# A change to a kernel

A Trainium2 kernel in raw Bass. Each change is traced through the code before it is run; then its result is given, and at the end why.

## The inputs

From the reference program:

~~~python
D_MODEL = 1024
BATCH = 1
SEQ = 256
DEPTH = 2
CHUNK = 64
HEAD_DIM = 64
ROT_DIM = HEAD_DIM // 4
ROPE_THETA = 500000.0
N_HEADS_A = 6
N_HEADS_B = 5
N_HEADS_C = 5
WIDTH_A = N_HEADS_A * HEAD_DIM
WIDTH_B = N_HEADS_B * HEAD_DIM
WIDTH_C = N_HEADS_C * HEAD_DIM
MIX_WIDTH = WIDTH_A + WIDTH_B + WIDTH_C
IDX_HEADS = 8
IDX_DIM = 64
TOPK_MAX = 256
PREV_CHUNKS = 8
BAND = (PREV_CHUNKS + 1) * CHUNK
REL_CLIP = 128
Q_BLOCK = 128
N_BRANCH = 3
FFN_HIDDEN = -(-8 * D_MODEL // (3 * 256)) * 256
RMS_EPS = 1e-6
FORGET_BIAS_LO = 2.0
FORGET_BIAS_HI = 6.0
SPLIT_SIZES = (WIDTH_A, WIDTH_A, WIDTH_A, IDX_HEADS * IDX_DIM, IDX_DIM, IDX_HEADS,
               3 * WIDTH_B, 3 * WIDTH_C, N_HEADS_C, N_BRANCH * D_MODEL)
IN_WIDTH = sum(SPLIT_SIZES)
N_MIXERS = 2
MOBA_HEADS = 16
MOBA_BLOCK = 256
MOBA_TOPK = 3
MOBA_Q_CHUNK = 32
DIL_GROUPS = ((128, 1), (512, 4), (2048, 16))
DIL_HEADS_PER_GROUP = 4
DIL_HEADS = DIL_HEADS_PER_GROUP * len(DIL_GROUPS)
DIL_BLOCK = 128
def setup_inputs(seed=0):
    out = dict(first_inputs(seed))
    for name, value in second_inputs(seed + 1).items():
        if name != "x":
            out[name + "_2"] = value
    return out
def setup_inputs(seed=0):
    import zlib
    import numpy as np
    out = dict(_drawn_inputs(seed))
    spreads = {}
    factors = {'ada_b': 3.32, 'norm1_g': 3.155}
    for name, (base, spread) in spreads.items():
        noise = np.random.default_rng([zlib.crc32(name.encode()), seed]).standard_normal(out[name].shape)
        drawn = base * np.exp(spread * noise) if base else spread * noise
        out[name] = __import__('jax').numpy.asarray(drawn.astype(out[name].dtype))
    for name, factor in factors.items():
        out[name] = (out[name] * factor).astype(out[name].dtype)
    return out
~~~

## The kernel

This version passes the check below. Parts that the changes do not touch are left out, as marked.

~~~python
from contextlib import ExitStack
import numpy as np
import concourse.bass as bass
from concourse import mybir
F32 = mybir.dt.float32
F32R = mybir.dt.float32r
I32 = mybir.dt.int32
ALU = mybir.AluOpType
ACT = mybir.ActivationFunctionType
AX_X = mybir.AxisListType.X
P = 128
S = 256
NT = S // P
D = 1024
KT = D // P
CW = 512
DEPTH = 2
DH = 64
CHUNK = 64
HA, HB, HC, HI = 6, 5, 5, 8
FFN = 2816
DFF = 4096
REL = 128
# ... lines 24 to 27 left out
RMS_EPS, LN_EPS = 1e-6, 1e-5
# ... lines 29 to 48 left out
def proj_pieces(j):
    out = []
    for a, b, d in zip(PROJ_SRC, PROJ_SRC[1:], PROJ_DST):
# ... lines 52 to 57 left out
        else:
            out.append([lo - j * CW, d, hi - lo])
    return out
NR = 5
NG, NC = 6, 3
ADA_HOME = (("gates",) * 8 + ("masks",) * 4, ("masks",) * 6 + ("gates",) * 4 + ("masks",) * 2)
NH = 5
NV = 5
UNIT_K = 2
SPLIT = 4
def constants():
# ... lines 69 to 74 left out
    parts.append(("tri", np.where(P + p <= np.arange(3 * P)[None, :], 1 / SCALE, 0.0)))
    rot = DH // 4
    inv = np.float32(500000.0) ** (-np.arange(0, rot, 2, dtype=np.float32) / np.float32(rot))
    parts.append(("inv", np.tile(inv.astype(np.float32)[None], (P, 1))))
    inv2 = (1.0 / (np.float32(10000.0) ** (np.arange(0, DH, 2, dtype=np.float32) / np.float32(DH)))).astype(np.float32)
    for t in range(NT):
        ang = ((t * P + p).astype(np.float32) * inv2[None]).astype(np.float32).astype(np.float64)
        parts.append((f"cc{t}", np.concatenate([np.cos(ang), np.cos(ang)], 1)))
        parts.append((f"ss{t}", np.concatenate([-np.sin(ang), np.sin(ang)], 1)))
    parts.append(("eps", np.tile(np.array([[RMS_EPS, LN_EPS]]), (P, 1))))
    for g, (window, dil) in enumerate(DIL):
        parts.append((f"dil{g}", np.where((d >= 0) & (d <= window) & (d % dil == 0), 0.0, NEG)))
# ... lines 87 to 90 left out
    return np.concatenate([a for _, a in parts], 1).astype(np.float32), at
# ... lines 92 to 101 left out
def plan():
    chunks, stream = [], []
    count = {"w": 0, "ada": 0, "vec": 0}
    pair = [0]
    def chunk(key, src, row0, ktiles, col0, ncols, steps=None):
        c = dict(key=key, kind="gemm", pair=pair[0] % 2, ncols=ncols, units=[])
        pair[0] += 1
        for k0 in range(0, ktiles, UNIT_K):
            n = min(UNIT_K, ktiles - k0)
            u = dict(kind="w", index=count["w"], n=n, ncols=ncols, src=(src, row0 + k0 * P, n, col0, ncols))
            u["tiles"] = [[(k0 + i, i)] for i in range(n)] if steps is None else steps[k0 // UNIT_K]
            count["w"] += 1
            c["units"].append(u)
        chunks.append(c)
        return c
    def vec(name, src, col0, ncols=CW):
        v = dict(kind="vec", index=count["vec"], name=name, src=(src, col0, ncols), ncols=ncols)
        count["vec"] += 1
        return v
    def ada(l, c):
        units = []
        for i in range(KT // UNIT_K):
            units.append(dict(kind="ada", index=count["ada"], l=l, c=c, i=i))
            count["ada"] += 1
        return dict(key=("ada", l, c), kind="ada", units=units)
    def ada_vecs(l, c):
        vs = [vec(("ada_b", l, c), ("ada_b", l), c * CW)]
        if c in (2, 3):
            vs.append(vec(("norm1_g", l, c - 2), ("norm1_g", l), (c - 2) * CW))
        if c in (8, 9):
            vs.append(vec(("norm2_g", l, c - 8), ("norm2_g", l), (c - 8) * CW))
        return vs
    def put(c, vec_args=None):
        stream.extend(c["units"][:-1])
        if vec_args:
            stream.append(vec(*vec_args))
        stream.append(c["units"][-1])
    def phase(parts, adas, summed=True, lead=0, tail=0):
        units = [(l, c, n) for l, c in adas for n in range(KT // UNIT_K)]
        made = {}
        total = sum(-(-args[3] // UNIT_K) for _, args in parts) - lead - tail
        seen = sent = 0
        for vec_args, args in parts:
            done = []
            c = chunk(*args)
            for n, u in enumerate(c["units"]):
                if vec_args and n == len(c["units"]) - 1:
                    stream.append(vec(*vec_args))
                stream.append(u)
                seen += 1
                while sent * total < (seen - lead) * len(units) and sent < len(units):
                    l, a, i = units[sent]
                    if i == 0:
                        made[l, a] = ada(l, a)
                    last_ = i == KT // UNIT_K - 1
                    if last_ and summed:
                        stream.extend(ada_vecs(l, a))
                    stream.append(made[l, a]["units"][i])
                    if last_:
                        done.append(made[l, a])
                    sent += 1
            if summed:
                chunks.extend(done)
        return list(made.values())
    for c in (2, 3, 0):
        a = ada(0, c)
        chunks.append(a)
        stream.extend(a["units"])
        stream.extend(ada_vecs(0, c))
    last_shift = ada(0, 1)
    chunks.append(last_shift)
    for l in range(DEPTH):
        start = len(stream)
        parts = []
        for j in range(N_PROJ):
            n = min(CW, PROJ_W - j * CW)
            parts.append(((("b_in", l, j), ("b_in", l), j * CW, n), (("proj", l, j), ("w_in", l), 0, KT, j * CW, n)))
        phase(parts, [(l, c) for c in ((4, 5, 6, 7), (6, 7, 8, 9))[l]], lead=(SPLIT, 6)[l])
        if l == 0:
            at = [n for n in range(start, len(stream)) if stream[n]["kind"] == "w"][1] + 1
            stream[at:at] = last_shift["units"] + ada_vecs(0, 1)
        parts = []
        for j in range(N_GATE):
            parts.append(((("b_gate", l, j), ("b_in", l), GATE + j * CW), (("gate", l, j), ("w_in", l), 0, KT, GATE + j * CW, CW)))
# ... lines 186 to 204 stand in the diff
            n = min(CW, FFN - j * CW)
            parts.append((None, (("ffg", l, j), ("w_ffn_in", l), 0, KT, j * CW, n)))
            parts.append((None, (("ffu", l, j), ("w_ffn_in", l), 0, KT, FFN + j * CW, n)))
        if l + 1 < DEPTH:
            parts.append((None, (("ffo", l, 0), ("w_ffn_out", l), 0, FFN // P, 0, CW)))
            phase(parts, [(l, 10), (l, 11)] + [(l + 1, c) for c in range(6)], lead=SPLIT, tail=3)
        else:
            phase(parts, [(l, 10), (l, 11)], lead=SPLIT, tail=8)
        for cc in range(1 if l + 1 < DEPTH else 0, D // CW):
            put(chunk(("ffo", l, cc), ("w_ffn_out", l), 0, FFN // P, cc * CW, CW))
    stream.extend(vec(("final_g", h), ("final_g",), h * CW) for h in range(2))
    for i in range(2):
        heads = (MOBA_H, DIL_H)[i]
        w = 3 * heads * DH
        for j in range(-(-w // CW)):
            n = min(CW, w - j * CW)
            put(chunk(("qkv", i, j), (("moba_w_qkv", "dil_w_qkv")[i],), 0, KT, j * CW, n))
        for cc in range(2):
            put(chunk(("wo", i, cc), (("moba_w_o", "dil_w_o")[i],), 0, heads * DH // P, cc * CW, CW))
        stream.extend(vec((v, i, h), (v, i), h * CW) for h in range(2) for v in ("ln_mix_g", "ln_mix_b"))
        for j in range(DFF // CW):
            put(chunk(("mi", i, j), ("mlp_w_in", i), 0, KT, j * CW, CW))
        for cc in range(2):
            put(chunk(("mo", i, cc), ("mlp_w_out", i), 0, DFF // P, cc * CW, CW))
        stream.extend(vec((v, i, h), (v, i), h * CW) for h in range(2) for v in ("ln_mlp_g", "ln_mlp_b"))
    for n, v in enumerate(v for v in stream if v["kind"] == "vec"):
        v["index"] = n
    for kind in ("ada", "w"):
        for n, u in enumerate(u for u in stream if u["kind"] == kind):
            u["index"] = n
    last = {}
    for c in chunks:
        place = c["pair"] if c["kind"] == "gemm" else ("ada", c["key"][2] % 2)
        c["before"] = last.get(place)
        last[place] = c["key"]
    return chunks, stream
def heads_one():
    out = [dict(kind="I", h=h, q=QI + h * DH, k=KI) for h in range(HI)]
    out += [dict(kind="B", h=h, q=QB + h * DH, k=KB + h * DH, v=VB + h * DH, o=(HA + h) * DH) for h in range(HB)]
    out += [dict(kind="C", h=h, q=QC + h * DH, k=KC + h * DH, v=VC + h * DH, o=(HA + HB + h) * DH) for h in range(HC)]
    out += [dict(kind="A", h=h, q=QA + h * DH, k=KA + h * DH, v=VA + h * DH, o=h * DH) for h in range(HA)]
    return out
def heads_two(i):
    n = (MOBA_H, DIL_H)[i]
    kind = "MD"[i]
    return [dict(kind=kind, h=h, q=h * DH, k=(n + h) * DH, v=(2 * n + h) * DH, o=h * DH) for h in range(n)]
def build(nc, dram, out, cat, book):
    with ExitStack() as ctx:
        program(nc, ctx, dram, out, cat, book)
def program(nc, ctx, dram, out, cat, book):
    chunks, stream = plan()
    by_key = {c["key"]: c for c in chunks}
    vec_of = {i["name"]: i for i in stream if i["kind"] == "vec"}
    ring = [i for i in stream if i["kind"] != "vec"]
    w_ring = [i for i in ring if i["kind"] == "w"]
    for n, i in enumerate(w_ring):
        i["slot"], i["turn"] = n % NR, n // NR
        i["evicts"] = w_ring[n - NR] if n >= NR else None
    ada_ring = [i for i in ring if i["kind"] == "ada"]
    for home, size in (("gates", NG), ("masks", NC)):
        last_in = {}
        mine = [i for i in ada_ring if ADA_HOME[i["l"]][i["c"]] == home]
        for n, i in enumerate(mine):
            i["home"], i["slot"], i["turn"] = home, n % size, n // size
            i["evicts"] = last_in.get(n % size)
            last_in[n % size] = i
    plan_at = [-(-nc.sbuf_base // 64) * 64]
    top = []
    def place(name, shape, dt=F32, at=None):
        size = int(np.prod(shape[1:])) * 4
        offset = plan_at[0] if at is None else at
        if at is None:
            plan_at[0] += -(-size // 32) * 32
        top.append(offset + size)
        t = nc.alloc_sbuf_tensor_at(name, list(shape), dt, offset=offset)
        return t, offset
    X, _ = place("x_rows", [P, NT, D])
    O, _ = place("o_rows", [P, NT, D])
    HT, _ = place("turned", [P, KT + 1, 2, S], F32R)
    RAW, _ = place("raw_units", [P, NR, UNIT_K, CW])
    HI_, _ = place("hi_units", [P, NH, UNIT_K, CW], F32R)
    LO, _ = place("lo_units", [P, NH, UNIT_K, CW], F32R)
    VEC, _ = place("row_vectors", [P, NV, CW])
    PROJ, union = place("proj_rows", [P, NT, PROJ_W])
    GATES, gates_at = place("gate_rows", [P, NT, 3 * D])
    ADA_G, _ = place("ada_units", [P, NG, UNIT_K, CW], at=gates_at)
    AT, _ = place("turned_wide", [P, DFF // P, 2, S], F32R, at=union)
    TG, _ = place("ffn_tanh", [P, 2, NT, CW], at=union + FFN // P * 2 * S * 4)
    RT, _ = place("mlp_relu", [P, 2, NT, CW], at=union + DFF // P * 2 * S * 4)
# ... lines 294 to 306 left out
    QKV, _ = place("qkv_rows", [P, NT, 3 * D], at=union)
    RTMP, _ = place("rotary_tmp", [P, 2, CW], at=union + DFF // P * 2 * S * 4)
    QKV_END = union + NT * 3 * D * 4
    QKT2, _ = place("qk_turned_2", [P, 3, 2 * S], at=QKV_END)
    PT2, _ = place("probs_turned_2", [P, 3, 3 * P], at=QKV_END + 3 * 2 * S * 4)
    plan_at[0] = -(-max(top) // 64) * 64
    SM, _ = place("scores", [P, 3, 3 * P])
    PT, pt_at = place("probs_turned", [P, 2, 3 * P])
    MB, _ = place("bias_masks", [P, HB, S])
    CM, cm_at = place("forget_masks", [P, HC, 3 * P])
    ADA_M, _ = place("ada_units_2", [P, NC, UNIT_K, CW], at=pt_at)
    assert pt_at + NC * UNIT_K * CW * 4 <= cm_at + HC * 3 * P * 4
    n_const = cat["eps"][1]
    CON, _ = place("constants", [P, n_const])
    DILM, _ = place("dilated_masks", [P, 3, S], at=cm_at)
    SMALL, _ = place("small", [P, 420])
    SQ = SM[:, :, :].rearrange("p a b -> p (a b)")[:, 0:NT * CW].rearrange("p (t n) -> p t n", t=NT)
    POS, _ = place("positions_int", [P, NT], I32)
    RB, _ = place("rel_rows", [DEPTH * HB, 2 * REL + 1], at=cm_at)
    RE, _ = place("rel_extended", [DEPTH * HB, 3 * P], at=cm_at + 2048)
# ... lines 327 to 336 left out
    COND, CT = small(KT), small(KT)
    POSF, ANG, KR, RED, COS, SIN = (small(NT), *(small(NT * 8) for _ in range(5)))
    MAX8 = small(16)
    ZN, ZA, ZE, ZU, ZL, ZD, LF, F8 = (small(NT * HC) for _ in range(8))
    MX, NM, RS, RR = (small(48) for _ in range(4))
# ... lines 342 to 395 left out
    def vec_ready(e, name):
        v = vec_of[name]
        e.wait_ge(vec_in[v["index"] % NV], 16 * (v["index"] // NV + 1))
        return VEC[:, v["index"] % NV, 0:v["ncols"]]
    vectors = [i for i in stream if i["kind"] == "vec"]
# ... lines 401 to 409 left out
    def _(sp):
# ... lines 411 to 413 left out
        for item in stream:
            if item["kind"] == "vec":
                n = item["index"]
# ... lines 417 to 425 left out
            if old is not None and old["kind"] == "w":
                sp.wait_ge(lo_ready.sem, lo_ready.at((old["index"], old["n"] - 1)))
            elif old is not None:
                sp.wait_ge(ada_used.sem, ada_used.at(old["index"]))
            if item["kind"] == "ada":
# ... lines 431 to 436 left out
                if ada_seen == KT:
# ... lines 438 to 440 left out
            else:
                src, row0, n, col0, ncols = item["src"]
                a = tile_rows(src)[row0:row0 + n * P, col0:col0 + ncols].rearrange("(k p) n -> p k n", p=P)
                key = item["index"]
# ... lines 445 to 457 left out
    def _(pool):
        for u in (i for i in ring if i["kind"] == "w"):
            s, n, w = u["index"] % NH, u["n"], u["ncols"]
            pool.wait_ge(hi_ready.sem, hi_ready.at(u["index"]))
            for b in range(n):
                pool.tensor_tensor(LO[:, s, b, 0:w], RAW[:, u["slot"], b, 0:w], HI_[:, s, b, 0:w].bitcast(F32),
                                   ALU.subtract).then_inc(lo_ready.sem, lo_ready.mark((u["index"], b)))
    @block.tensor
    def _(pe):
        todo = [c for c in chunks]
        def pair_free(c):
            if c["before"][0] == "mi":
                pe.wait_ge(act_side.sem, act_side.at(("relu", *c["before"][1:])))
            else:
                pe.wait_ge(drained.sem, drained.at(c["before"]))
        def unit(c, i, A, tiles=range(NT)):
            u = c["units"][i]
            if i == 0 and tiles[0] == 0 and c["before"] is not None:
                pair_free(c)
            s, w = u["index"] % NH, u["ncols"]
            nt = [(a, b) for tile in u["tiles"] for a, b in tile]
            for t in tiles:
                for m, (a, b) in enumerate(nt):
                    if t == tiles[0]:
                        pe.wait_ge(lo_ready.sem, lo_ready.at((u["index"], b)))
                    xs = A[:, a, :, t * P:(t + 1) * P]
                    passes = ((0, HI_), (0, LO), (1, HI_))
                    for q, (part, W) in enumerate(passes):
                        ins = pe.matmul(BANK[2 * c["pair"] + t][:, 0:w], xs[:, part, :], W[:, s, b, 0:w],
                                        start=(i == 0 and m == 0 and q == 0),
                                        stop=(i == len(c["units"]) - 1 and m == len(nt) - 1 and q == 2))
            if tiles[-1] == NT - 1:
                ins.then_inc(unit_used.sem, unit_used.mark(u["index"]))
            elif i == len(c["units"]) - 1:
                ins.then_inc(product.sem, product.mark(("first tile", c["key"])))
        def ending(A):
            c = todo.pop(0)
            n = len(c["units"])
            for i in range(n - SPLIT):
                unit(c, i, A)
            for t in range(NT):
                for i in range(max(0, n - SPLIT), n):
                    unit(c, i, A, (t,))
# ... lines 501 to 510 left out
        def beginning(tag, src, ready, A):
            c = todo.pop(0)
            assert len(c["units"]) == SPLIT
            turn_tile(tag, src, 0, ready)
            turn_tile(tag, src, 1, ready)
            for i in range(SPLIT):
                pe.wait_ge(turned_lo.sem, turned_lo.at((tag, "tile", i // 2)))
                unit(c, i, A, (0,))
                if i >= 2:
                    turn_tile(tag, src, i, ready)
            for i in range(SPLIT):
                pe.wait_ge(turned_lo.sem, turned_lo.at((tag, "tile", 2 + i // 2)))
                unit(c, i, A, (1,))
        def ada_sum(c):
            _, l, n = c["key"]
            if c["before"] is not None:
                pair_free(c)
            pe.wait_ge(ada_used.sem, ada_used.at(c["units"][-1]["index"]))
            pe.matmul(BANK[SB_[n % 2]][:, :], con("ones"), MOD[:, n * CW:(n + 1) * CW],
                      start=True, stop=True).then_inc(product.sem, product.mark(c["key"]))
        def gemms(A, n=None, until=None):
            while todo and (todo[0]["key"][0] in until or todo[0]["kind"] == "ada"):
# ... lines 533 to 535 left out
                else:
                    for i in range(len(c["units"])):
                        unit(c, i, A)
        def turn(tag, src, groups, n, ready, ntiles=KT):
# ... lines 540 to 552 left out
        def turn_and_start(tag, src, ready, A, ntiles=KT, turned_before=0, between=None):
            n_groups = -(-ntiles // 2)
            c = todo.pop(0)
            for n in range(n_groups + 1):
# ... lines 557 to 560 left out
                if n:
                    pe.wait_ge(turned_lo.sem, turned_lo.at((tag, n - 1)))
                    unit(c, n - 1, A)
        def wide(tag, n, name):
# ... lines 565 to 567 left out
            for i in range(len(c["units"])):
# ... lines 569 to 631 left out
        for l in range(DEPTH):
# ... lines 633 to 661 left out
            def branch(cc, b):
                assert todo[0]["key"] == ("branch", l, cc, b)
                c = todo.pop(0)
                for i in range(len(c["units"])):
# ... lines 666 to 676 left out
            branch(0, "B")
            pe.wait_ge(turned_lo.sem, turned_lo.at((tag, 0)))
            branch(0, "A")
# ... lines 680 to 683 left out
            branch(1, "B")
            branch(1, "A")
# ... lines 686 to 690 left out
            for j in range(n_ff):
                if j < n_ff:
                    for what in ("ffg", "ffu"):
                        if (what, j) != ("ffg", 0):
                            c = todo.pop(0)
                            assert c["key"] == (what, l, j)
                            for i in range(len(c["units"])):
# ... lines 698 to 702 left out
        for i in range(2):
# ... lines 704 to 717 left out
            for j in range(DFF // CW):
                if j:
                    c = todo.pop(0)
                    for u in range(len(c["units"])):
# ... lines 722 to 725 left out
    last_unit = {c["key"]: c["units"][-1]["index"] for c in chunks if c["kind"] == "gemm"}
# ... lines 727 to 740 left out
    def _(act):
        w_units = [i for i in ring if i["kind"] == "w"]
        done = [0]
        def prep(upto):
            while done[0] < min(upto, len(w_units)):
                u = w_units[done[0]]
                s, n, w = u["index"] % NH, u["n"], u["ncols"]
                raw_ready(act, u)
                if u["index"] >= NH:
                    act.wait_ge(unit_used.sem, unit_used.at(u["index"] - NH))
                act.activation(HI_[:, s, 0:n, 0:w], RAW[:, u["slot"], 0:n, 0:w], ACT.Copy)\
                    .then_inc(hi_ready.sem, hi_ready.mark(u["index"]))
                done[0] += 1
        def prep_chunk(key, ahead=NH):
            prep(last_unit[key] + 1 + ahead)
        def turn_hi(tag, A, ntiles=KT, order=None, part=slice(None)):
            for m, g in list(enumerate(order or range(-(-ntiles // 2))))[part]:
                n = min(2, ntiles - 2 * g)
                act.wait_ge(turned.sem, turned.at((tag, g)))
                act.activation(A[:, 2 * g:2 * g + n, 0, :], BANK[(TQ, TP)[m % 2]][:, 0:n * S].rearrange("p (k s) -> p k s", k=n),
# ... lines 761 to 766 left out
        def turn_hi_tile(tag, A, n):
            t, half = n // 2, n % 2
            act.wait_ge(turned.sem, turned.at((tag, "tile", n)))
            act.activation(A[:, 4 * half:4 * half + 4, 0, t * P:(t + 1) * P],
# ... lines 771 to 787 left out
        def across_norm(key, tag, event, next_tag):
            m = min(SPLIT, len(by_key[key]["units"]))
# ... lines 790 to 862 left out
        for l in range(DEPTH):
# ... lines 864 to 870 left out
            for j in range(N_PROJ):
                prep_chunk(("proj", l, j))
                if (l, j) == (1, 0):
                    act.wait_ge(ada_used.sem, ada_used.at(by_key["ada", 1, 5]["units"][-1]["index"]))
                    bias_rows(1)
            first = by_key[("gate", l, 0)]["units"][0]["index"]
# ... lines 877 to 895 left out
            for cc in range(2):
                for b in "CBA":
                    prep_chunk(("branch", l, cc, b), 3)
                    if (cc, b) == (1, "C"):
                        turn_hi(("y", l), AT, part=slice(0, 2))
            turn_hi(("y", l), AT, part=slice(2, 4))
            prep_chunk(("wout", l, 0))
            squares(("n2", l), 0, (rows, ("x", ("mid1", l), 0)))
            across_norm(("wout", l, 1), ("n2", l), ("mid1", l), ("n2", l))
# ... lines 905 to 917 left out
            first = by_key[("ffo", l, 0)]["units"][0]["index"]
# ... lines 919 to 924 left out
        for i in range(2):
# ... lines 926 to 946 left out
            first = by_key[("mo", i, 0)]["units"][0]["index"]
# ... lines 948 to 952 left out
    def _(dve):
# ... lines 954 to 965 left out
        for n, i in enumerate(ring):
            if i["kind"] == "w":
                pos_in_stream[i["index"]] = n
        ada_units = [(n, i) for n, i in enumerate(ring) if i["kind"] == "ada"]
# ... lines 970 to 973 left out
        def may_begin(l, c):
            earlier = [key for key in ada_order[:ada_order.index(("ada", l, c))] if key[2] % 2 == c % 2]
            return not earlier or earlier[-1] in ada_drained
        def ada_upto(n):
            while ada_done[0] < len(ada_units) and ada_units[ada_done[0]][0] < n:
                _, u = ada_units[ada_done[0]]
                if u["i"] == 0:
                    if not may_begin(u["l"], u["c"]):
                        return
                ada_done[0] += 1
                cols = slice(u["c"] * CW, (u["c"] + 1) * CW)
                dve.wait_ge(ada_in[u["home"]][u["slot"]], 16 * (u["turn"] + 1))
                raw = ada_raw(u)
                partial = BANK[SB_[u["c"] % 2]][:, :]
                for k in range(UNIT_K):
                    kt = u["i"] * UNIT_K + k
                    if kt == 0:
                        link(v.tensor_scalar(partial, raw[:, k, :], COND[:, kt:kt + 1], None, ALU.mult))
                        continue
                    total = MOD[:, cols] if kt == KT - 1 else partial
                    ins = v.scalar_tensor_tensor(total, raw[:, k, :], COND[:, kt:kt + 1], partial, ALU.mult, ALU.add)
                    if k < UNIT_K - 1:
                        link(ins)
                tell(ins, ada_used, u["index"])
        def ada_drain(key):
            _, l, c = key
# ... lines 1000 to 1002 left out
            ada_drained.append(key)
            name = {2: "norm1_g", 3: "norm1_g", 8: "norm2_g", 9: "norm2_g"}.get(c)
# ... lines 1005 to 1011 left out
        def before(key):
            i = order.index(key)
            nxt = next((c for c in chunks[i + 1:] if c["kind"] == "gemm"), None)
            if nxt is not None:
                ada_upto(pos_in_stream[min(nxt["units"][-1]["index"] + 1, len(pos_in_stream) - 1)])
        def after(key):
            i = order.index(key) + 1
            while i < len(order) and order[i][0] == "ada":
                ada_upto(1 + max(n for n, u in ada_units if (u["l"], u["c"]) == order[i][1:]))
                ada_drain(order[i])
                i += 1
        def turn_lo(tag, A, ntiles=KT, order=None, part=slice(None)):
            for m, g in list(enumerate(order or range(-(-ntiles // 2))))[part]:
                n = min(2, ntiles - 2 * g)
                dve.wait_ge(turned_hi.sem, turned_hi.at((tag, g)))
                tell(v.tensor_tensor(A[:, 2 * g:2 * g + n, 1, :], BANK[(TQ, TP)[m % 2]][:, 0:n * S].rearrange("p (k s) -> p k s", k=n),
                                A[:, 2 * g:2 * g + n, 0, :].bitcast(F32), ALU.subtract),
# ... lines 1029 to 1035 left out
        def turn_lo_tile(tag, A, n):
            t, half = n // 2, n % 2
            dve.wait_ge(turned_hi.sem, turned_hi.at((tag, "tile", n)))
            part = A[:, 4 * half:4 * half + 4, :, t * P:(t + 1) * P]
# ... lines 1040 to 1112 left out
        def attention(tag, heads, mask_of, weave, pipe, outputs, late=None):
            for k in range(len(heads) + pipe["weigh"]):
# ... lines 1115 to 1142 left out
                if late:
                    late(k)
# ... lines 1145 to 1150 left out
        def scaled_output(tag):
            def put(h, hd, bank):
                m = 2 * h
                if h % 2 == 0:
                    dve.wait_ge(exped.sem, exped.at((tag, h + 1)))
                    link(v.reciprocal(RR[:, m:m + 4], RS[:, m:m + 4]))
                dve.wait_ge(headed.sem, headed.at((tag, h)))
                tell(v.tensor_tensor(O[:, :, hd["o"]:hd["o"] + DH], bank[:, 384:512].rearrange("p (t d) -> p t d", t=NT),
                                RR[:, m:m + 2].unsqueeze(2).to_broadcast([P, NT, DH]), ALU.mult),
                    head_out, (tag, h))
            return put
# ... lines 1162 to 1188 left out
        v.memset(HT[0:64, KT, :, :].bitcast(F32), 0.0)
        for n, c in enumerate((2, 3, 0)):
            ada_upto(KT // UNIT_K * (n + 1))
# ... lines 1192 to 1198 left out
        ada_upto(ada_units[12][0] + 1)
        ada_drain(("ada", 0, 0))
        for l in range(DEPTH):
            if l == 0:
                h_rows(("n1", l), 0, (0,))
                ada_upto(ada_units[13][0] + 1)
                turn_lo(("n1", l), HT, part=slice(0, 1))
                ada_upto(ada_units[14][0] + 1)
                turn_lo(("n1", l), HT, part=slice(1, 2))
                ada_upto(ada_units[15][0] + 1)
# ... lines 1209 to 1227 left out
            for j in range(N_PROJ):
                key = ("proj", l, j)
                if j < N_PROJ - 1:
                    before(key)
                b = vec_ready(dve, ("b_in", l, j))
                banks = product_ready(dve, key)
                for t in range(NT):
                    for at, to, m in proj_pieces(j):
                        ins = v.tensor_tensor(PROJ[:, t, to:to + m], banks[t][:, at:at + m], b[:, at:at + m], ALU.add)
                tell(ins, drained, key)
                if j == 1:
                    rope(QA, 2 * HA, l)
                if j == 3:
                    rope(QI, HI + 1, l)
                    wi = PROJ[:, :, WI:WI + HI]
                    v.tensor_copy(KEY2.rearrange("p t (two d) -> p t two d", two=2),
                                  PROJ[:, :, KI:KI + DH].unsqueeze(2).to_broadcast([P, NT, 2, DH]))
                    link(v.tensor_scalar(wi, wi, float(np.float32(HI ** -0.5 * DH ** -0.5)), None, ALU.mult))
                after(key)
            z = PROJ[:, :, FC:FC + HC]
            as2 = lambda a: a.rearrange("p (t h) -> p t h", t=NT)
            link(v.tensor_scalar(as2(ZN), z, -1.0, None, ALU.mult))
            say(v.tensor_tensor(as2(ZA), as2(ZN), z, ALU.min), ("nabs", l))
            def log_forget(step, l=l):
                if step == 0:
                    dve.wait_ge(act_side.sem, act_side.at(("ze", l)))
                    say(v.tensor_scalar(ZU, ZE, 1.0, None, ALU.add), ("zu", l))
                    link(v.scalar_tensor_tensor(ZD, ZU, -1.0, ZE, ALU.add, ALU.subtract))
                    link(v.reciprocal(ZA, ZU))
                    link(v.tensor_tensor(ZD, ZD, ZA, ALU.mult))
                else:
                    dve.wait_ge(act_side.sem, act_side.at(("zl", l)))
                    link(v.tensor_tensor(ZL, ZL, ZD, ALU.subtract))
                    say(v.scalar_tensor_tensor(LF, ZN, 0.0, ZL, ALU.max, ALU.add), ("logf", l))
            def logf_wide(c, l=l):
                for t in range(NT):
                    ins = v.tensor_scalar(LB[:, t, :], con("ones"), LF[:, t * HC + c:t * HC + c + 1], None, ALU.mult)
                say(ins, ("logf_wide", l, c))
            def mask_of(hd, l=l):
                if hd["kind"] == "B":
                    return MB[:, hd["h"], ::-1], MB[:, hd["h"], 0:P][:, ::-1]
                if hd["kind"] == "C":
                    return CM[:, hd["h"], 0:S], CM[:, hd["h"], S:S + P]
                return IDX[:, 0:S], IDX[:, S:S + P]
            first = by_key[("gate", l, 0)]["units"][0]["index"]
            def weave(k, l=l):
                if k in (1, 2):
                    log_forget(k - 1)
                if k == 3:
                    dve.wait_ge(forget.sem, forget.at((l, "cols")))
                    link(v.tensor_copy(F8, BANK[TP][:, 0:2 * HC]))
                    logf_wide(0)
                elif 4 <= k < 4 + HC:
                    c = k - 4
                    dve.wait_ge(forget.sem, forget.at((l, c)))
                    v.scalar_tensor_tensor(CM[:, c, 0:S], BANK[TP][:, 0:S], F8[:, HC + c:HC + c + 1], con("causal"), ALU.subtract, ALU.add)
                    link(v.scalar_tensor_tensor(CM[:, c, S:S + P], BANK[TP][:, 0:P], F8[:, c:c + 1], con("causal")[:, P:S], ALU.subtract, ALU.add))
                    if c + 1 < HC:
                        logf_wide(c + 1)
                if HI - HB <= k < HI:
                    h = k - (HI - HB)
                    dve.wait_ge(bias_in[h], 16 * (l + 1))
                    link(v.scalar_tensor_tensor(MB[:, h, :], MB[:, h, :], 1 / SCALE, con("band")[:, ::-1], ALU.mult, ALU.add))
            def late(k, l=l):
                u = k - GATE_STEP
                if u > 0 and u % 4 == 0:
                    key = ("gate", l, u // 4 - 1)
                    b = vec_ready(dve, ("b_gate", l, u // 4 - 1))
                    banks = product_ready(dve, key)
                    j = u // 4 - 1
                    v.tensor_tensor(GATES[:, 0, j * CW:(j + 1) * CW], banks[0][:, :], b, ALU.add)
                    tell(v.tensor_tensor(GATES[:, 1, j * CW:(j + 1) * CW], banks[1][:, :], b, ALU.add), drained, key)
                r = k - (HI + 2)
                if 0 <= r < TOPK // 8:
                    for a, cols in ((0, slice(0, S)), (8, slice(S, S + P))):
                        ins = v.max(MAX8[:, a:a + 8], IDX[:, cols])
                    link(ins)
                    for a, cols in ((0, slice(0, S)), (8, slice(S, S + P))):
                        ins = v.match_replace(IDX[:, cols], MAX8[:, a:a + 8], IDX[:, cols], PICKED)
                    link(ins)
                    if r == TOPK // 8 - 1:
                        link(v.tensor_scalar(IDX[:, :], IDX[:, :], PICKED, NEG, ALU.not_equal, ALU.mult))
            attention(l, heads_one(), mask_of, weave, ONE, scaled_output(l), late)
# ... lines 1311 to 1317 stand in the diff
                for t in range(NT):
                    g = GATES[:, t, j * CW:(j + 1) * CW]
                    ins = v.scalar_tensor_tensor(O[:, t, cc * CW:(cc + 1) * CW] if b == "C" else g, g, 1.0, banks[t][:, :], ALU.add, ALU.mult)
                tell(ins, drained, key)
                if b != "C":
                    for t in range(NT):
                        ins = v.tensor_tensor(O[:, t, cc * CW:(cc + 1) * CW], O[:, t, cc * CW:(cc + 1) * CW],
                                              GATES[:, t, j * CW:(j + 1) * CW], ALU.add)
                    if b == "A":
                        say(ins, ("y", l, cc))
                    else:
                        link(ins)
            o_order = (3, 2, 1, 0)
            turn_lo(("o", l), HT, order=o_order, part=slice(0, 2))
            link(v.tensor_copy(HT[64:128, KT, :, :], HT[64:128, 5, :, :].bitcast(F32)))
            say(v.memset(HT[64:128, 5, :, :].bitcast(F32), 0.0), ("halves", l))
            turn_lo(("o", l), HT, order=o_order, part=slice(2, 4))
            for b in "CBA":
                branch_out(0, b)
            branch_out(1, "C")
            turn_lo(("y", l), AT, part=slice(0, 2))
            branch_out(1, "B")
            branch_out(1, "A")
            turn_lo(("y", l), AT, part=slice(2, 4))
            def add_to_x(key, gain, factor, tmp_of, event, coef):
                cc = key[-1]
                before(key)
                banks = product_ready(dve, key)
                for t in range(NT):
                    ins = v.scalar_tensor_tensor(tmp_of(t), banks[t][:, :], factor, MOD[:, gain + cc * CW:gain + (cc + 1) * CW], ALU.mult, ALU.mult)
                tell(ins, drained, key)
                for t in range(NT):
                    xs = X[:, t, cc * CW:(cc + 1) * CW]
                    ins = v.tensor_tensor(xs, xs, tmp_of(t), ALU.add)
                say(ins, ("x", event, cc))
                after(key)
                if coef is not None:
                    scaled(cc, coef)
            wout_tmp = lambda t: GATES[:, t, D:D + CW]
            add_to_x(("wout", l, 0), 2 * D, 0.5, wout_tmp, ("mid1", l), 4 * D)
            across_rms(("wout", l, 1), 2 * D, 0.5, wout_tmp, ("mid1", l), ("n2", l), 4 * D, 3 * D, ("n2", l))
            n_ff = -(-FFN // CW)
            for j in range(n_ff):
                n = min(CW, FFN - j * CW)
                kg, ku = ("ffg", l, j), ("ffu", l, j)
                before(kg)
                banks = product_ready(dve, kg)
                dve.wait_ge(act_side.sem, act_side.at(("tg", l, j)))
                for t in range(NT):
                    ins = v.scalar_tensor_tensor(TG[:, j % 2, t, 0:n], TG[:, j % 2, t, 0:n], 1.0, banks[t][:, 0:n], ALU.add, ALU.mult)
                tell(ins, drained, kg)
                after(kg)
                if j:
                    turn_lo_ffn(("a", l), j - 1, CW // P)
                before(ku)
                banks = product_ready(dve, ku)
                for t in range(NT):
                    ins = v.scalar_tensor_tensor(O[:, t, (j % 2) * CW:(j % 2) * CW + n], TG[:, j % 2, t, 0:n], 0.5, banks[t][:, 0:n], ALU.mult, ALU.mult)
                tell(ins, drained, ku)
                after(ku)
            turn_lo_ffn(("a", l), n_ff - 1, (FFN - (n_ff - 1) * CW) // P)
            ffo_tmp = lambda t: TG[:, 0, t, :]
            more = l + 1 < DEPTH
            following = ("n1", l + 1) if more else "final"
            add_to_x(("ffo", l, 0), 5 * D, 1.0, ffo_tmp, ("end", l), D if more else None)
            across_rms(("ffo", l, 1), 5 * D, 1.0, ffo_tmp, ("end", l), following, D if more else None, 0,
                       following if more else ("x", 0))
        stats = STAT.rearrange("p (t c s) -> p t c s", t=NT, c=2)
        def residual(key):
            banks = product_ready(dve, key)
            for t in range(NT):
                xs = X[:, t, 0:CW]
                ins = v.scalar_tensor_tensor(xs, xs, ALPHA, banks[t][:, :], ALU.mult, ALU.add)
            tell(ins, drained, key)
            for t in range(NT):
                ins = v.bn_stats(stats[:, t, 0, :], X[:, t, 0:CW])
            link(ins)
        def across_ln(key, tag, names, next_tag):
            g_name, b_name, i = names
            def take(t, step):
# ... lines 1398 to 1425 left out
        for i in range(2):
# ... lines 1427 to 1429 left out
            for j in range(-(-w // CW)):
# ... lines 1431 to 1434 left out
                for t in range(NT):
                    if rot:
# ... lines 1437 to 1440 left out
                        v.tensor_tensor(four(RTMP[:, 0, 0:rot]), four(px), wide(f"cc{t}"), ALU.mult)
# ... lines 1442 to 1509 left out
def unit_index(key):
    chunks, _ = plan()
    return next(c for c in chunks if c["key"] == key)["units"][0]["index"]
dil_at = unit_index(("mi", 0, 0))
_INS = ["x", "c", "positions", "ada_w", "ada_b", "norm1_g", "w_in", "b_in", "rel_bias", "w_branch", "w_out",
# ... lines 1515 to 1534 left out
~~~

## The check

Each version is built for the chip and then run in the instruction-level simulator with its race detector on. The run must end, and the outputs must be finite and agree with the reference within bounds. A version can fail by a data race, a semaphore race, a deadlock, NaN or inf, wrong values, a read of memory that it has not written, or a refusal by the build. The simulator fills memory that was never written with NaN and refuses most reads of bytes that still belong to an earlier tile.

## Change 1, to the kernel above

~~~diff
--- before.py
+++ after.py
@@ -186,19 +186,23 @@
         phase(parts, [])
         late = [ada(l, 8), ada(l, 9)] if l == 0 else []
         late_units = [u for a in late for u in a["units"]]
+        def send_late(n):
+            stream.extend(late_units[:n])
+            del late_units[:n]
         for cc in range(D // CW):
             for b, k0, kn, st in (("C", 5, 3, [[[(8, 0)], [(6, 1)]], [[(7, 0)]]]),
                                   ("B", 3, 3, [[[(3, 0)], [(4, 1)]], [[(5, 0)]]]),
                                   ("A", 0, 3, [[[(0, 0)], [(1, 1)]], [[(2, 0)]]])):
                 put(chunk(("branch", l, cc, b), ("w_branch", l), k0 * P, kn, cc * CW, CW, steps=st))
-                for _ in range(2 if b == "A" else 1):
-                    stream.extend(late_units[:1])
-                    late_units = late_units[1:]
-        for a in late:
-            stream.extend(ada_vecs(*a["key"][1:]))
+                send_late({(0, "A"): 3, (1, "B"): 1, (1, "A"): 1}.get((cc, b), 0))
         for cc in range(D // CW):
-            put(chunk(("wout", l, cc), ("w_out", l), 0, KT, cc * CW, CW))
+            c = chunk(("wout", l, cc), ("w_out", l), 0, KT, cc * CW, CW)
+            for n, u in enumerate(c["units"]):
+                stream.append(u)
+                send_late(1)
             if cc == 0:
+                for a in late:
+                    stream.extend(ada_vecs(*a["key"][1:]))
                 chunks.extend(late)
         parts = []
         for j in range(-(-FFN // CW)):
@@ -1311,7 +1315,8 @@
             def branch_out(cc, b):
                 n = "ABC".index(b)
                 key = ("branch", l, cc, b)
-                before(key)
+                if l == 0 and cc == 1:
+                    ada_upto(1 + ada_units[32 + "CBA".index(b)][0])
                 banks = product_ready(dve, key)
                 j = (n * D + cc * CW) // CW
                 dve.wait_ge(act_side.sem, act_side.at(("gate", l, j)))
~~~

### Trace

1. Hunks in order.
 - Hunk 1a adds `send_late(n)`, which moves n units of ada (0,8) and (0,9) from `late_units` to `stream`.
 - Hunk 1b changes the late sends after branch chunks: 3 after (0,"A"), 1 after (1,"B"), 1 after (1,"A").
 - Hunk 1c sends one late unit after each w_out unit and moves the `ada_vecs` of both late sums from before wout 0 to after its units. It touches `ADA_M` slots, `ada_used`, `VEC` slots and the order of the sync queue.
 - Hunk 2 replaces `before(key)` in `branch_out` with `ada_upto(1 + ada_units[32 + ...][0])`, only for l == 0 and cc == 1. It touches `MOD`, the `SB_` banks and `ada_used`.

2. Numbering of the ada units in ring order. Each ada has KT // UNIT_K = 4 units.
 - c = 2, 3, 0 give 0..11 and `last_shift` gives 12..15.
 - The projection phase of layer 0 sends c = 4..7, giving 16..31.
 - The late ones are 32..35 for c = 8 and 36..39 for c = 9.
 The constant 32 in hunk 2 therefore names the first late unit, and C, B, A take 32, 33, 34.

3. The new stream of layer 0. A branch chunk has kn = 3 and so two w units; wout 0 has four, called u0..u3. The order is:
 (0,C) (0,B) (0,A) 32 33 34 (1,C) (1,B) 35 (1,A) 36 u0 37 u1 38 u2 39 u3, then vectors, then wout 1.
 The count is 3 + 1 + 1 + 3 = 8, so no unit is lost. In layer 1 `late_units` is empty and the slices do nothing. `del late_units[:n]` mutates the list that the closure sees, so no rebinding problem arises.

4. Slots. `ADA_HOME[0]` puts c = 8 and 9 in "masks", with NC = 3. These are the first units of that home:
 32→slot 0, 33→1, 34→2, 35→0 (evicts 32), 36→1 (evicts 33), 37→2 (evicts 34), 38→0 (evicts 35), 39→1 (evicts 36).
 The sync queue holds each load behind `sp.wait_ge(ada_used.sem, ada_used.at(old["index"]))`. The guard of the first load over the attention buffers is in lines left out, so it is not judged.

5. Does the vector move starve a reader or change a slot? No vector stands between the old and new place, since wout chunks carry none. Vector indices and slots therefore stay the same. Their reader is `ada_drain`, reached from `after(("wout", 0, 0))`. The vectors follow u3, which wout 0 needs anyway. The move alone closes.

6. Does the Vector engine consume enough at (1,C)? `branch_out(1, "C")` runs `ada_upto` through unit 32, before `product_ready`. `may_begin(0, 8)` needs (0,6) drained; it was placed in `chunks` during the projection phase and drained by `after`. Unit 32 waits for its load, which evicts nothing. With 32 used, the sync queue passes 35 and loads both (1,A) units.

7. Scalar side at the same place: `prep_chunk(("branch", l, cc, b), 3)` calls `prep(last_unit + 1 + 3)`, three units past the chunk. For (1,C) these are both (1,B) units and the first (1,A) unit. The last lies behind 35, which is released by 32. Then `turn_hi(("y", l), AT, part=slice(0, 2))` runs, and the Vector engine's `turn_lo` of slice(0, 2) passes.

8. At (1,B): prep wants both (1,A) units and u0. u0 lies behind 36, which evicts 33. `branch_out(1, "B")` does 33 before its product wait. This closes too.

9. At (1,A): let L be the index of the last (1,A) unit. `prep(L + 4)` covers indices up to L + 3, that is u0 = L+1, u1 = L+2, u2 = L+3. For each one, `raw_ready(act, u)` holds the Scalar queue until the raw load is in.
 - u0 is behind 36: released.
 - u1 is behind 37, which evicts 34. `branch_out(1, "A")` does 34: released.
 - u2 is behind 38, which evicts 35. Who marks 35?

10. Search for the mark of 35. `tell(ins, ada_used, u["index"])` is reached only through `ada_upto`. In `branch_out(1, "A")` the bound is `1 + ada_units[34][0]`, and the loop condition `ada_units[ada_done[0]][0] < n` stops after 34. Earlier calls cannot have taken 35, because it cannot be loaded over slot 0 before 32 is used, and 32 is first needed in step 6. The next `ada_upto` that can take it is `before(key)` in `add_to_x(("wout", l, 0), ...)`, whose bound runs up to the first ffg unit. That would cover 35..39.

11. What stands between `branch_out(1, "A")` and that call on the Vector queue? The line is `turn_lo(("y", l), AT, part=slice(2, 4))`. It begins with `dve.wait_ge(turned_hi.sem, turned_hi.at((tag, g)))` for g = 2 and 3. Is there an ada step inside `turn_lo`? The layer 0 start puts `ada_upto` by hand between its `turn_lo` calls, and the printed body of the loop has only the wait and the subtraction.

12. Who makes turned_hi ("y", 2)? The Scalar engine does, in `turn_hi(("y", l), AT, part=slice(2, 4))`, placed after the `for cc` loop and so after the prep of (1,A). The Trainium skill (TensorE page) gives the Scalar and Vector queues as strict FIFO, so neither passes its own wait. The cycle is:
 - Scalar: prep of u2 waits for the raw load of u2.
 - Sync: that load is behind 38, which waits for `ada_used` of 35.
 - Vector: 35 is behind `turn_lo` of ("y", 2), which waits for turned_hi ("y", 2).
 - Scalar: turned_hi ("y", 2) is behind the prep of u2.

13. Can another party break it? The PE may finish (1,A) and turn y, since those units were prepared, but it does not write `ada_used`. Pool only subtracts after `hi_ready`. In the old order `before(key)` at each branch consumed ada units up to the end of the next gemm chunk, so nothing that the prep reached lay behind an unconsumed unit. Hunk 2 removes that cover exactly where hunk 1 puts 38 in front of u2.

14. Remaining places. Unit 39 evicts 36 and would be released by `before(("wout", 0, 0))`, along with 35. It is never reached. Layer 1 has no late units: dropping `before` there leaves no ada unit between its branch and wout chunks, so nothing is owed. No new operand form appears.

15. Weighing. The cycle of step 12 depends only on queue order and counted slots, so it holds on every schedule in layer 0, before any output of that layer. No earlier race or unwritten read follows from the printed lines. The forecast is a deadlock, with sync held at ada unit 38, Scalar at u2 of wout 0 and Vector at the turned y group 2.

Verdict before the run: it deadlocks (chance of passing: 4 in 100).

### Result

The version deadlocked.

~~~text
DeadlockException: Deadlock detected!
simulate(): machine quiescent with 18 timeline(s) still parked — deadlock:
  core 0 I-11787: parked on SemWait { wait: SyncWait { sync_type: semaphore, id: 100, ant_name: Some("raw_in0"), wait_mode: sem_ge_imm, wait_value: Some(240), wait_reg: None }, receive_overhead_ns: 4 }
  core 0 I-14518: parked on SemWait { wait: SyncWait { sync_type: semaphore, id: 140, ant_name: Some("turned_hi"), wait_mode: sem_ge_imm, wait_value: Some(11), wait_reg: None }, receive_overhead_ns: 7 }
  core 0 I-1590: parked on SemWait { wait: SyncWait { sync_type: semaphore, id: 132, ant_name: Some("hi_ready"), wait_mode: sem_ge_imm, wait_value: Some(71), wait_reg: None }, receive_overhead_ns: 35 }
[cut]
~~~

## Trying a fix

Steps 9 to 12 found this cycle. `raw_in0` at 240 is w unit 70, u2 of wout 0; Pool's `hi_ready` at 71 is the same unit; `turned_hi` at 11 is likely ("y", 0) group 2. The message is cut before sync's wait. Unit 35 must be used before that turn.

~~~diff
--- before.py
+++ after.py
@@ -1317,5 +1317,5 @@
                 key = ("branch", l, cc, b)
                 if l == 0 and cc == 1:
-                    ada_upto(1 + ada_units[32 + "CBA".index(b)][0])
+                    ada_upto(1 + ada_units[{"C": 32, "B": 33, "A": 35}[b]][0])
                 banks = product_ready(dve, key)
                 j = (n * D + cc * CW) // CW
~~~

Unit 35 needs only slot 0, freed by 32 at (1,C), and stands before the (1,A) units, so the Vector engine can take it there. Its mark releases 38 and then u2. Unit 39 stands behind u2, beyond the reach of that prep, and `before(("wout", 0, 0))` takes 36, which it evicts. Counts, slots and space stay the same. The left-out guard on the first load over the attention buffers remains the main risk. Chance of passing: 84 in 100.

The patched version passed the check.

The pass confirms that using unit 35 in `branch_out(1, "A")` opens the circle; the patched version was not run on a chip. The patch cures the fault and keeps the new load order whole. It gives up the later place of unit 35's sums, which now stand before the wait for the (1,A) product. The pass also shows no harm from the left-out guard, but does not test it alone.

## Why change 1 failed

Rule, from the code: a raw load queued behind an ada load waits, through `ada_used`, for the unit which that ada load evicts. That unit must be used before the Vector engine waits, directly or through another engine, for work that comes after the prep of that raw load in the Scalar queue.

Before the change, `before(key)` in `branch_out` took the ada units by their place in the stream, so its bound followed each move. A chip would hang too (not run), since the waits are real semaphores.

The trace in hindsight. The forecast was right, and steps 9 to 12 decided it. Step 10's ground for "Earlier calls cannot have taken 35" is thin. What settles it is that the attention and the cc = 0 branches print no `ada_upto` call, and the three calls at cc = 1 end at 32, 33 and 34. Some lines of `attention` are left out, so for those the ground is the run, in which 35 was not used in time. Step 13 puts the old bound of `before(key)` at the end of the next gemm chunk. The `+ 1` carries it to the first weight unit after that chunk, and that is what covers the third unit that the prep of a branch reaches when the next chunk has two units.

Step 4 left the guard of the first load over the attention buffers open because its lines are not printed. The patched version changes only how far the call at (1,A) runs, from 34 to 35, and it passes, which supports steps 11 and 12. The trace named no second fault.

To carry over. When prefetch loads and weight loads share one in-order load queue, check each weight unit that a prep call reaches. Every unit evicted by a load ahead of it must be consumed before the consumer waits, directly or through another engine, for work queued after that prep.
